# A change to a kernel

A Trainium2 kernel in Tile. Each change is traced through the code before it is run; then its result is given, and at the end why.

## The inputs

From the reference program:

~~~python
D_MODEL = 1024
BATCH = 1
SEQ = 256
DEPTH = 1
MEM_LEN = 256
GDN_HEADS = 4
GDN_DK = 128
GDN_DV = 128
GDN_CONV = 4
GDN_CHUNK = 64
SB_HEADS = 8
SB_DH = 64
SB_QBLOCK = 128
MEM_HEADS = 4
MEM_DH = 128
N_BRANCHES = 3
N_EXPERTS = 32
TOP_K = 4
D_FF = D_MODEL
SWIGLU_LIMIT = 7.0
SWIGLU_ALPHA = 1.702
MOE_BLOCK = 128
LN_EPS = 1e-5
NORM_EPS = 1e-6
DEEPNORM_ALPHA = (2 * DEPTH) ** 0.25
DEEPNORM_BETA = (8 * DEPTH) ** -0.25
GDN_QK = GDN_HEADS * GDN_DK
GDN_V = GDN_HEADS * GDN_DV
SB_W = SB_HEADS * SB_DH
MEM_W = MEM_HEADS * MEM_DH
GDN_CONV_CH = 2 * GDN_QK + GDN_V
IN_SIZES = (GDN_QK, GDN_QK, GDN_V, GDN_V, GDN_HEADS, GDN_HEADS, SB_W, SB_W, SB_W, MEM_W, N_BRANCHES * D_MODEL)
D_IN = sum(IN_SIZES)
kernel_name = 'hybrid_gdn_stickbreak_memxattn_moe_deepnorm'
_drawn_inputs = setup_inputs
def setup_inputs(seed: int = 0) -> dict:
    key = jax.random.key(seed)
    ks = jax.random.split(key, 24)
    f32 = jnp.float32
    nrm = lambda k, shape, scale: jax.random.normal(k, shape, f32) * scale
    dt = jnp.exp(jax.random.uniform(ks[5], (DEPTH, GDN_HEADS), f32, np.log(1e-3), np.log(1e-1)))
    return {
        'x': nrm(ks[0], (BATCH, SEQ, D_MODEL), 1.0),
        'mem': nrm(ks[1], (BATCH, MEM_LEN, D_MODEL), 1.0),
        'w_in': nrm(ks[2], (DEPTH, D_MODEL, D_IN), D_MODEL ** -0.5),
        'w_conv': nrm(ks[3], (DEPTH, GDN_CONV, GDN_CONV_CH), GDN_CONV ** -0.5),
        'a_log': jnp.log(jax.random.uniform(ks[4], (DEPTH, GDN_HEADS), f32, 1.0, 16.0)),
        'dt_bias': dt + jnp.log(-jnp.expm1(-dt)),
        'gdn_norm_w': 1.0 + nrm(ks[6], (DEPTH, GDN_DV), 0.01),
        'w_mem_kv': nrm(ks[7], (DEPTH, D_MODEL, 2 * MEM_W), D_MODEL ** -0.5),
        'w_p_gdn': nrm(ks[8], (DEPTH, GDN_V, D_MODEL), GDN_V ** -0.5),
        'w_p_sb': nrm(ks[9], (DEPTH, SB_W, D_MODEL), SB_W ** -0.5),
        'w_p_mem': nrm(ks[10], (DEPTH, MEM_W, D_MODEL), MEM_W ** -0.5),
        'w_o': nrm(ks[11], (DEPTH, D_MODEL, D_MODEL), D_MODEL ** -0.5 * DEEPNORM_BETA),
        'ln1_g': 1.0 + nrm(ks[12], (DEPTH, D_MODEL), 0.01),
        'ln1_b': nrm(ks[13], (DEPTH, D_MODEL), 0.01),
        'w_router': nrm(ks[14], (DEPTH, D_MODEL, N_EXPERTS), D_MODEL ** -0.5),
        'b_router': nrm(ks[15], (DEPTH, N_EXPERTS), 0.01),
        'w_gate_up': nrm(ks[16], (DEPTH, N_EXPERTS, D_MODEL, 2 * D_FF), D_MODEL ** -0.5),
        'b_gate_up': nrm(ks[17], (DEPTH, N_EXPERTS, 2 * D_FF), 0.01),
        'w_down': nrm(ks[18], (DEPTH, N_EXPERTS, D_FF, D_MODEL), D_FF ** -0.5 * DEEPNORM_BETA),
        'b_down': nrm(ks[19], (DEPTH, N_EXPERTS, D_MODEL), 0.01),
        'ln2_g': 1.0 + nrm(ks[20], (DEPTH, D_MODEL), 0.01),
        'ln2_b': nrm(ks[21], (DEPTH, D_MODEL), 0.01),
    }
def setup_inputs(seed=0):
    import zlib
    import numpy as np
    out = dict(_drawn_inputs(seed))
    spreads = {}
    factors = {'gdn_norm_w': 31.833,
     'ln1_g': 9.48,
     'ln1_b': 17.524,
     'b_router': 37.821,
     'b_gate_up': 21.418,
     'b_down': 41.865,
     'ln2_g': 200.0,
     'ln2_b': 191.577,
     'mem': 3.528,
     'w_mem_kv': 3.499,
     'w_p_mem': 3.706}
    for name, (base, spread) in spreads.items():
        noise = np.random.default_rng([zlib.crc32(name.encode()), seed]).standard_normal(out[name].shape)
        drawn = base * np.exp(spread * noise) if base else spread * noise
        out[name] = jnp.asarray(drawn.astype(out[name].dtype))
    for name, factor in factors.items():
        out[name] = (out[name] * factor).astype(out[name].dtype)
    return out
~~~

## The kernel

This version passes the check below. Parts that the changes do not touch are left out, as marked.

~~~python
import math
from contextlib import ExitStack
import concourse.bass as bass
import concourse.tile as tile
from concourse import mybir
from concourse._compat import with_exitstack
F32 = mybir.dt.float32
F32R = mybir.dt.float32r
I32 = mybir.dt.int32
U32 = mybir.dt.uint32
AF = mybir.ActivationFunctionType
OP = mybir.AluOpType
AX = mybir.AxisListType
PSUM = bass.MemoryType.PSUM
P = 128
T = 256
D = 1024
KT = D // P
NE = 32
CAP = 64
NRAW, NHL, NA, NB, XB, IFAT, LPP, Y1, Y2, Y3, SG, MG = 3, 3, 4, 3, 1, 13, 1, 3, 3, 3, 4, 2
# ... lines 22 to 26 left out
def tile_layer(ctx, tc, x, xT, memT, w_in, w_convT, a_log, dt_bias, gdn_norm_w, w_mem_kv, w_p_gdn, w_p_sb,
# ... lines 28 to 34 left out
    const = ctx.enter_context(tc.tile_pool(name="const", bufs=1))
    mo = ctx.enter_context(tc.tile_pool(name="moec", bufs=1))
    smal = ctx.enter_context(tc.tile_pool(name="smal", bufs=2))
    wraw = ctx.enter_context(tc.tile_pool(name="wraw", bufs=1))
    def ctile(shape, name, dt=F32, pool=const, tag=None, padded=None):
        return pool.tile(shape, dt, name=name, tag=tag or name, padded_shape=padded)
    V = {}
# ... lines 42 to 57 left out
    lp = ctx.enter_context(tc.tile_pool(name="lp", bufs=1))
    whl = ctx.enter_context(tc.tile_pool(name="whl", bufs=1))
# ... lines 60 to 69 left out
    def turn(pool, tag, n, shape, name, dt=F32, **kw):
        i = used.get(tag, 0)
        used[tag] = i + 1
        return pool.tile(shape, dt, name=name, tag=f"{tag}{i % n}", **kw)
    class Piece:
        def __init__(self, src, name, by="c", load=True):
            _, self.k, self.c = src.shape
            self.name, self.by, self.parts = name, by, []
            raw = turn(wraw, "raw", NRAW, [P, 2048], name)
# ... lines 79 to 81 left out
        def split(self):
# ... lines 83 to 86 left out
            hl = turn(whl, "hl", NHL, [P, 2, k, c], f"{self.name}s{h}", F32R, padded_shape=[P, 2, k, 1024 // k])
            nc.scalar.copy(hl[:, 0], src)
            V["split"] = nc.vector.tensor_tensor(hl[:, 1], src, hl[:, 0].bitcast(F32), OP.subtract)
            self.parts.append(hl)
        def cols(self, k, c0, c1):
            if self.by == "k":
                hl, k = self.parts[k * 2 // self.k], k % (self.k // 2)
            elif self.by == "c":
# ... lines 95 to 101 left out
    def split_to(src, hi, lo, name, nsplit, eng):
        raw = turn(wraw, "raw", NRAW, [P, 2048], name).rearrange("p (k c) -> p k c", c=T)
        st = KT // nsplit
        for q in range(nsplit):
            ks = slice(q * st, (q + 1) * st)
            eng.dma_start(raw[:, ks], src[:, ks])
            nc.scalar.copy(hi[:, ks], raw[:, ks])
            nc.vector.tensor_tensor(lo[:, ks], raw[:, ks], hi[:, ks].bitcast(F32), OP.subtract)
    def split_ps(ps, hi, lo):
        nc.scalar.copy(hi, ps)
        nc.vector.tensor_tensor(lo, ps, hi.bitcast(F32), OP.subtract)
    xh = ctile([P, KT, T], "xh", F32R, pool=lp)
    xl = ctile([P, KT, T], "xl", F32R, pool=lp)
    X = (xh, xl)
    def first_pieces(wsrc):
        xr = turn(wraw, "raw", NRAW, [P, KT, T], "xT")
        w = Piece(wsrc[:, :, 0:256], "wq0", load=False)
        hl = [turn(whl, "hl", NHL, [P, 2, KT, P], f"wq0s{h}", F32R) for h in range(2)]
        w.parts = hl
        xsrc = kview(xT)
        for q in range(4):
            ks = slice(2 * q, 2 * q + 2)
            nc.sync.dma_start(xr[:, ks], xsrc[:, ks])
            nc.sync.dma_start(w.raw[:, ks], wsrc[:, ks])
            for raw, hi, lo in ((xr[:, ks], xh[:, ks], xl[:, ks]),
                                (w.raw[:, ks, 0:P], hl[0][:, 0, ks], hl[0][:, 1, ks]),
                                (w.raw[:, ks, P:2 * P], hl[1][:, 0, ks], hl[1][:, 1, ks])):
                order(nc.scalar.copy(hi, raw), phase["load"])
                nc.vector.tensor_tensor(lo, raw, hi.bitcast(F32), OP.subtract)
# ... lines 131 to 143 left out
    ident = sel_mask("ident", [([[-1, P]], 0, 1, OP.is_equal)], const)
# ... lines 145 to 173 left out
    nc.gpsimd.tensor_tensor(ring[64], blk64, m32, OP.subtract)
    nc.gpsimd.tensor_tensor(m32, m32, m16, OP.subtract)
    nc.gpsimd.tensor_tensor(m16, m16, m8, OP.subtract)
    ring[32], ring[16] = m32, m16
    def chunks(name, full):
        m = ctile([P, 64], name, pool=ac)
        nc.gpsimd.tensor_tensor(m, full[:, 0:64], full[:, 64:P], OP.add)
        return m
    identc = chunks("identc", ident)
    trc = chunks("trc", triu64)
    stri64 = ctile([P, 64], "stri64", pool=ac)
    nc.gpsimd.tensor_tensor(stri64, trc, identc, OP.subtract)
    mneg = ctile([P, 64], "mneg", pool=ac)
    nc.gpsimd.tensor_scalar(mneg, trc, -NEG, NEG, op0=OP.mult, op1=OP.add)
# ... lines 188 to 212 left out
    def proj_T(xs, evac, name, n=KT, nm=2):
# ... lines 214 to 222 left out
    def proj_tok(xs, name, pc):
        def run(w):
# ... lines 225 to 227 left out
            for i in range(2):
                tsl = slice(i * P, (i + 1) * P)
                yield from acc3(ps[:, i * T:(i + 1) * T], lambda k: (xs[0][:, k, tsl], xs[1][:, k, tsl]),
                                lambda k: w.cols(k, 0, 256), KT)
            nc.scalar.copy(V[name][:, :, 256 * pc:256 * pc + 256], ps.rearrange("p (i c) -> p i c", i=2))
        return run
    def evac_to(dst, pc):
        def f(g, ps):
            nc.scalar.copy(dst[:, 2 * pc:2 * pc + 2, :].rearrange("p a b -> p (a b)"), ps)
        return f
    def z_evac(pc):
        def f(g, ps):
            if pc == 0:
                V["z"] = ctile([P, 4, T], "z", pool=wk, tag="sv")
            evac_to(V["z"], pc)(g, ps)
        return f
    def conv_evac(b, pc, cs, name):
        def evac(g, ps):
            for j in range(2):
# ... lines 247 to 250 left out
                nc.scalar.activation(dst, src, AF.Copy, scale=wcv[:, ct, 3:4])
                for sh in (1, 2, 3):
                    nc.vector.scalar_tensor_tensor(dst[:, sh:], src[:, :T - sh], wcv[:, ct, 3 - sh:4 - sh],
                                                   dst[:, sh:], op0=OP.mult, op1=OP.add)
# ... lines 255 to 266 left out
    ysb = ctile([P, 2, 4, T], "ysb", F32R, pool=lp)
# ... lines 268 to 270 left out
    def ab_piece(w):
        ps = psl("ps_ab")
        yield from acc3(ps[:, :T], lambda k: w.cols(k, 0, P), lambda k: (xh[:, k, :], xl[:, k, :]), KT)
        V["gabT"] = tmp.tile([P, T], F32, name="gabT", tag="t2", padded_shape=[P, 2 * T])
        nc.vector.tensor_copy(V["gabT"][0:8, :], ps[0:8, :T])
    def ab_post():
        yield
        ps = psl("ps_abt")
        for i in range(2):
            nc.tensor.transpose(ps[:, i * 8:(i + 1) * 8], V["gabT"][0:8, i * P:(i + 1) * P], ident[0:8, 0:8])
        ab3 = ps[:, :16].rearrange("p (i c) -> p i c", i=2)
        act(beta, ab3[:, :, 4:8], AF.Sigmoid)
        nc.vector.tensor_tensor(ga, ab3[:, :, 0:4], dtb[:, None, :].to_broadcast([P, 2, 4]), OP.add)
        yield
    CH = (slice(0, 64), slice(64, 128))
    def bc8(m):
        return m[:, None, :].to_broadcast([P, 8, 64])
    def gdn_chain():
# ... lines 289 to 292 left out
        act(spa, spa, AF.Ln, bias=one_c)
        nc.vector.tensor_scalar(spb, ga, 0.0, None, op0=OP.max)
        nc.vector.tensor_tensor(spa, spa, spb, OP.add)
        act(alog, alog, AF.Exp)
        gdec = ctile([P, 2, 4], "gdec", pool=wk)
        nc.vector.scalar_tensor_tensor(gdec, spa, -1.0, alog[:, None, :].to_broadcast([P, 2, 4]),
# ... lines 299 to 315 left out
        nc.vector.tensor_tensor(ekd, gcl[:, :, 4:8], ngc, OP.add)
# ... lines 317 to 322 left out
        for i in range(2):
            ps = psl(f"ps_gcb{i}")
            p3 = ps.rearrange("p (h t) -> p h t", h=4)
            for h in range(4):
                nc.tensor.matmul(p3[:, h, :], gdec[:, i, h:h + 1].to_broadcast([P, P]), triu64, start=True, stop=True)
            act(egb[:, i], p3, AF.Exp)
            for rows in CH:
                nc.vector.tensor_tensor(decT[rows, 4 * i:4 * i + 4, :], p3[rows, :, rows],
                                        mneg[rows, None, :].to_broadcast([64, 4, 64]), OP.add)
            yield
        nc.vector.tensor_tensor(decT, decT, ngc.rearrange("p i h -> p (i h)")[:, :, None].to_broadcast([P, 8, 64]), OP.add)
        act(decT, decT, AF.Exp)
        ps = psl("ps_bb")
        p3 = ps.rearrange("p (g t) -> p g t", g=8)
        for g in range(8):
            for rows in CH:
                nc.tensor.matmul(p3[rows, g, :], beta[rows, g // 4, g % 4:g % 4 + 1].to_broadcast([64, 64]),
                                 identc[rows, :], start=True, stop=True)
# ... lines 341 to 343 left out
        for src, kq, nm in ((ck, 0, "k"), (cq, 1, "q")):
            for hp in range(2):
# ... lines 346 to 353 left out
                act(rsf, ps, AF.Ln, bias=eps6)
                if kq:
                    act(rsf, rsf, AF.Exp, scale=-0.5, bias=lnq)
                else:
                    act(rsf, rsf, AF.Exp, scale=-0.5)
# ... lines 359 to 367 left out
        for i in range(2):
            ps = psl(f"ps_kt{i}")
            p3 = ps.rearrange("p (h t) -> p h t", h=4)
            for h in range(4):
                nc.tensor.transpose(p3[:, h, :], KQ[:, i, h, 0, :], ident)
            for h in range(4):
                nc.scalar.activation(Kp[:, i, h, :], p3[:, h, :], AF.Copy, scale=bege[:, i, h:h + 1])
# ... lines 375 to 378 left out
            for h in range(4):
                nc.tensor.transpose(p3[:, h, :], cv[:, h, i * P:(i + 1) * P], ident)
# ... lines 381 to 383 left out
        for i in range(2):
# ... lines 385 to 387 left out
            for h in range(4):
                for rows in CH:
                    nc.tensor.matmul(p4[rows, h], KQ[:, i, h, 0, rows], KQ[:, i, h, :, rows], start=True, stop=True)
            gs = slice(4 * i, 4 * i + 4)
            for rows in CH:
                nc.vector.tensor_tensor(B[rows, i, :, rows], p4[rows, :, 0, :], dbT[rows, gs, :], OP.mult)
            nc.vector.tensor_tensor(atT[:, gs, :], p4[:, :, 1, :], decT[:, gs, :], OP.mult)
# ... lines 395 to 400 left out
        def bc4(m):
            return m[:, None, :].to_broadcast([P, 4, P])
        YB = ctile([P, 2, 4, P], "YB", pool=wk1, tag="ck")
        A_ = ctile([P, 2, 4, P], "A", pool=wk1, tag="cq")
        def solve_steps(i):
            def t4(tag):
                return sv_pool.tile([P, 4, P], F32, name=f"{tag}{i}", tag=tag)
            def turned(dst, src, name):
                ps = psl(name)
                p3 = ps.rearrange("p (h t) -> p h t", h=4)
                for h in range(4):
                    nc.tensor.transpose(p3[:, h, :], src[:, h, :], ident)
                nc.scalar.copy(dst, p3)
                return dst
            A = turned(A_[:, i], B[:, i], f"ps_A{i}")
            NB, NA = t4("nB"), t4("nA")
# ... lines 417 to 419 left out
            nc.gpsimd.tensor_tensor(Y, bc4(ident), NB, OP.subtract)
            yield
            N2B, N2A = t4("n2B"), t4("n2A")
            nc.scalar.copy(N2B, mm4(f"pN2B{i}", NA, NB))
# ... lines 424 to 426 left out
            nc.scalar.copy(N4A, mm4(f"pN4A{i}", N2B, N2A))
            Yn = t4("y1")
            nc.vector.tensor_tensor(Yn, Y, mm4(f"pX{i}", N2A, Y), OP.add)
# ... lines 430 to 432 left out
            nc.vector.tensor_tensor(Yn, Y, mm4(f"pY{i}", N4A, Y), OP.add)
            Y = Yn
            yield
            for size, tg in ((16, "y1"), (32, "y0"), (64, "")):
# ... lines 437 to 439 left out
                G = t4("n2A")
                nc.scalar.copy(G, mm4(f"pG{size}{i}", UA, Y))
                yield
                Yn = t4(tg) if tg else YB[:, i]
                nc.vector.tensor_tensor(Yn, Y, mm4(f"pY{size}{i}", YA, G), OP.subtract)
# ... lines 445 to 450 left out
        for i in range(2):
            nc.scalar.copy(u[:, i], mm4(f"pu{i}", YB[:, i], Vp[:, i]))
# ... lines 453 to 456 left out
        for n in range(4):
            yield
            i, r0 = n // 2, 64 * (n % 2)
            rows = slice(r0, r0 + 64)
            if n == 0:
                vn = u[:, 0]
            else:
                ps = psl(f"ps_v{n}")
                p3 = ps.rearrange("p (h t) -> p h t", h=4)
                for h in range(4):
                    nc.tensor.matmul(p3[rows, h, :], wT[:, i, h, rows], S[:, h, :], start=True, stop=True)
                vn = sbp.tile([P, 4, P], F32, name=f"vn{n}", tag="rec", bufs=3)
                nc.vector.tensor_tensor(vn[rows], u[rows, i], p3[rows], OP.subtract)
# ... lines 470 to 472 left out
            for h in range(4):
                if n:
                    nc.tensor.matmul(p3[:, h, :], S[:, h, :], qg[:, i, h, rows], start=True, stop=False)
                nc.tensor.matmul(p3[:, h, :], vn[rows, h, :], atT[rows, 4 * i + h, :], start=(n == 0), stop=True)
            nc.scalar.copy(oT[:, :, n * 64:(n + 1) * 64], p3)
            if n < 3:
                ps = psl(f"ps_s{n}")
                p3 = ps.rearrange("p (h t) -> p h t", h=4)
                for h in range(4):
                    nc.tensor.matmul(p3[:, h, :], kd[rows, i, h, :], vn[rows, h, :], start=True, stop=True)
# ... lines 483 to 485 left out
                else:
                    for h in range(4):
                        nc.vector.scalar_tensor_tensor(S2[:, h, :], S[:, h, :], egb[:, i, h, r0 + 63:r0 + 64],
                                                       p3[:, h, :], op0=OP.mult, op1=OP.add)
# ... lines 490 to 492 left out
        for hp in range(2):
# ... lines 494 to 501 left out
            act(rsf, ps, AF.Ln, scale=1.0 / 128, bias=eps6)
            act(rsf, rsf, AF.Exp, scale=-0.5)
            nc.vector.scalar_tensor_tensor(o2, o2, nw, rs, op0=OP.mult, op1=OP.mult)
    def sb_pair(hp):
# ... lines 506 to 508 left out
        for s0, t0, zc in ((0, 0, slice(0, T)), (P, P, slice(T, T + P))):
            for j in range(2):
                nc.tensor.matmul(pz[j][:, zc], skT[CH[j], hp, s0:s0 + P], sqT[CH[j], hp, t0:T], start=True, stop=True)
        for j in range(2):
            nc.scalar.activation(z[:, j, :], pz[j][:, :384], AF.Copy, scale=isc)
# ... lines 514 to 516 left out
        act(e, e, AF.Ln, bias=one_c)
        sp = e
        nc.vector.scalar_tensor_tensor(sp, z, 0.0, e, op0=OP.max, op1=OP.add)
        sb = stri[:, None, :].to_broadcast([P, 2, P])
# ... lines 521 to 524 left out
        nc.scalar.copy(hi, sp)
        nc.vector.tensor_tensor(lo, sp, hi.bitcast(F32), OP.subtract)
        w = z
        for _ in range(Y1):
# ... lines 529 to 531 left out
        for n, v in enumerate((hi, lo)):
            nc.tensor.matmul(p3, trilo, v[:, :, 0:T], start=(n == 0), stop=False)
        for n, v in enumerate((hi, lo)):
            nc.tensor.matmul(p3[:, :, P:T], ones_r, v[:, :, T:T + P], start=False, stop=(n == 1))
        nc.vector.tensor_tensor(w[:, :, 0:T], z[:, :, 0:T], p3, OP.subtract)
        ps1 = psl(f"ps_i1{hp}")
        p3 = ps1[:, :T].rearrange("p (j t) -> p j t", j=2)
        for n, v in enumerate((hi, lo)):
            nc.tensor.matmul(p3, trilo, v[:, :, T:T + P], start=(n == 0), stop=(n == 1))
        nc.vector.tensor_tensor(w[:, :, T:T + P], z[:, :, T:T + P], p3, OP.subtract)
# ... lines 542 to 546 left out
        for _ in range(Y2):
            yield
        py = psl(f"ps_y{hp}")
        for s_, t0, wc in ((0, 0, slice(0, T)), (1, P, slice(T, T + P))):
# ... lines 551 to 556 left out
    def staggered(gens, depth, gap):
        gens, live, wait = list(gens), [], 0
        while gens or live:
            if gens and len(live) < depth and wait <= 0:
                live.append(gens.pop(0))
# ... lines 562 to 570 left out
        yield from staggered([sb_pair(hp) for hp in range(4)], 2, SG)
        V["sb"] = True
    msc = 128 ** -0.5
    def mem_head(h):
        ps = psl(f"ps_ms{h}")
# ... lines 576 to 579 left out
        nc.vector.tensor_reduce(mx, p3, AX.X, OP.max)
# ... lines 581 to 583 left out
        for i in range(2):
            act(pe[:, i, :], p3[:, i, :], AF.Exp, scale=msc, bias=mx[:, i:i + 1],
# ... lines 586 to 589 left out
        for _ in range(Y3):
# ... lines 591 to 593 left out
        for i in range(2):
            for m in range(2):
                nc.tensor.transpose(pt3[:, m, i * P:(i + 1) * P], pe[:, i, m * P:(m + 1) * P], ident)
        pT = sbz.tile([P, 2, T], F32, name=f"pT{h}", tag="spl", bufs=1, padded_shape=[P, 2, 768])
        nc.scalar.copy(pT, pt3)
# ... lines 599 to 601 left out
        py = psl(f"ps_my{h}")
# ... lines 603 to 609 left out
        yield from staggered([mem_head(h) for h in range(4)], 2, MG)
    mh = ctile([P, KT, T], "mh", F32R, pool=lp)
    ml = ctile([P, KT, T], "ml", F32R, pool=lp)
    def gdn_out():
        oT = V["oT"]
        yg = ctile([P, 2, 4, T], "yg", F32R, pool=lp, tag="mq")
        for hp in range(2):
            sg = tmp2(f"sgz{hp}")
            hs = slice(2 * hp, 2 * hp + 2)
# ... lines 619 to 623 left out
        V["mixT"] = ctile([P, KT, T], "mixT", pool=lp, tag="mix")
        dump("oT", oT)
    gts = {}
    def gate_tile(key):
        n = 4 * key[0] + 2 * key[1] + key[2]
        if n in (6, 7):
            if n == 6:
                V["gx"] = V["ew"].tile([P, 2, 2, T], F32, name="gate6", tag="xg", bufs=XB)
            return V["gx"][:, n - 6]
        tag, bufs = {4: ("el", 2), 5: ("el", 2), 10: ("el", 2), 11: ("el", 2)}.get(n, ("e3", 3))
        return V["ew"].tile([P, 2, T], F32, name=f"gate{n}", tag=tag, bufs=bufs)
# ... lines 635 to 639 left out
    def wp_run(b, hb):
        def evac(half, ps):
            mixT = V["mixT"]
            d0 = 4 * hb + 2 * half
            ds_ = slice(d0, d0 + 2)
            p3 = ps.rearrange("p (a t) -> p a t", a=2)
            g2 = gts[b, hb, half]
            if b == 0:
                nc.vector.tensor_tensor(mixT[:, ds_, :], p3, g2, OP.mult)
            else:
                nc.vector.tensor_tensor(g2, p3, g2, OP.mult)
                (nc.vector if b == 2 else nc.gpsimd).tensor_tensor(mixT[:, ds_, :], mixT[:, ds_, :], g2, OP.add)
            if b == 2:
                if "mx" not in V:
                    V["mx"] = [ctile([P, KT, T], nm, F32R, pool=lp, tag=tg) for nm, tg in (("mxh", "mq"), ("mxl", "ysb"))]
                split_ps(mixT[:, ds_, :], V["mx"][0][:, ds_, :], V["mx"][1][:, ds_, :])
        def run(w):
            yield from proj_T(V[f"y{b}"], evac, f"p{b}{hb}", n=4, nm=4)(w)
        return run
    l1T = ctile([P, 2, KT], "l1T", pool=mo)
    gW = ctile([P, KT, NE], "gW", pool=mo)
    c1 = ctile([P, NE], "c1", pool=mo)
    c0 = ctile([P, NE], "c0", pool=mo)
# ... lines 663 to 675 stand in the diff
        order(nc.vector.tensor_reduce(gbs[:, 0, :], gW.rearrange("p k e -> p e k"), AX.X, OP.add), V["split"])
        order(nc.vector.tensor_reduce(gbs[:, 1, :], bW.rearrange("p k e -> p e k"), AX.X, OP.add), V["split"])
        for _ in range(4):
            yield
        ps_c = psl("ps_c01")
        nc.tensor.matmul(ps_c[:, 0:2 * NE], ones, gbs.rearrange("p a e -> p (a e)"), start=True, stop=True)
        nc.scalar.copy(c1, ps_c[:, 0:NE])
        nc.vector.tensor_tensor(c0, ps_c[:, NE:2 * NE], brt, OP.add)
        yield
    mhalf = ccol(-0.5, "mhalf", pool=mo)
    iot = ctile([P, P], "iot", pool=mo)
    nc.gpsimd.iota(iot.rearrange("p (a b) -> p a b", a=2), pattern=[[0, 2], [1, 64]], base=1, channel_multiplier=0,
                   allow_small_or_imprecise_dtypes=True)
    if cap < 64:
        nc.gpsimd.memset(iot[:, cap:64], 1e6)
        nc.gpsimd.memset(iot[:, 64 + cap:128], 1e6)
    ioe = ctile([P, NE], "ioe", pool=mo)
    nc.gpsimd.iota(ioe, pattern=[[1, NE]], base=0, channel_multiplier=0, allow_small_or_imprecise_dtypes=True)
    G = ctile([P, 2, NE], "G", pool=mo)
    sel = ctile([P, 2, NE], "sel", pool=mo)
    rank = ctile([P, 2, NE], "rank", pool=mo)
    slots = {}
    cnt = [0]
# ... lines 699 to 709 left out
    def up_piece(e, k, reg=None):
        gu = w_gate_up[e:e + 1] if reg is None else w_gate_up[bass.ds(reg, 1)]
        return etile(gu[:, k * P:(k + 1) * P, :].rearrange("a p c -> p a c"), f"wu{e}_{k}")
    def down_piece(e, k, reg=None):
        dn = w_down[e:e + 1] if reg is None else w_down[bass.ds(reg, 1)]
        return etile(dn[:, k * 2 * P:(k + 1) * 2 * P, :].rearrange("o (a p) c -> p (o a) c", p=P), f"wd{e}_{k}",
                     2 if (e, k) == (nexp - 1, 3) else 1)
    WU, WD = {}, {}
    plan = []
    for e in range(nexp + 1):
        if e < nexp:
            plan += [(WU, up_piece, e, k) for k in range(KT)]
        if e > 0:
            plan += [(WD, down_piece, e - 1, k) for k in range(4)]
    def load_next():
        dst, fn, e, k = plan.pop(0)
        dst.setdefault(e, []).append(fn(e, k))
    def end_gdn():
        gdn.close()
        V["x1p"] = ctx.enter_context(tc.tile_pool(name="x1p", bufs=1, side="right"))
        wA = ctx.enter_context(tc.tile_pool(name="wA", bufs=1, side="right", reuse_waits="tile"))
        V["x1"] = ctile([P, 2, D], "x1", pool=V["x1p"])
        nc.gpsimd.dma_start(V["x1"], x.rearrange("(i p) d -> p i d", p=P))
# ... lines 733 to 735 left out
        def f():
            chains.append(chain())
# ... lines 738 to 748 left out
    def piece(src, name, run, before=None, after=None, **kw):
        pieces.append((src, name, run, before, after, kw))
    def in_cols(c0, n=256):
        return kview(w_in)[:, :, c0:c0 + n]
    for b, (nm, cs) in enumerate((("q", cq), ("k", ck), ("v", cv))):
        for pc in range(2):
            piece(in_cols(512 * b + 256 * pc), f"w{nm}{pc}", proj_T(X, conv_evac(b, pc, cs, nm), f"{nm}{pc}"),
# ... lines 756 to 759 left out
        yield from gdn_chain()
        end_gdn()
    piece(in_cols(2048, P), "wab", ab_piece, by="all", after=start(gdn_and_end))
    for nm, cc, dst in (("sq", 2056, sqT), ("sk", 2568, skT)):
        for pc in range(2):
            piece(in_cols(cc + 256 * pc), f"w{nm}{pc}", proj_T(X, evac_to(dst, pc), f"{nm}{pc}"))
    for pc in range(2):
        piece(in_cols(3080 + 256 * pc), f"wsv{pc}", proj_tok(X, "sv", pc), by="k", after=start(sb_chain) if pc else None)
    for pc in range(2):
        piece(in_cols(3592 + 256 * pc), f"wmq{pc}", proj_T(X, evac_to(mqT, pc), f"mq{pc}"),
              before=(lambda: split_to(kview(memT), mh, ml, "memT", 1, nc.sync)) if pc == 0 else None)
    for pc in range(2):
        piece(kview(w_mem_kv)[:, :, 256 * pc:256 * pc + 256], f"wmk{pc}",
              proj_T((mh, ml), evac_to(mkT, pc), f"mk{pc}"), after=start(mem_chain) if pc else None)
    for pc in range(2):
        piece(kview(w_mem_kv)[:, :, 512 + 256 * pc:768 + 256 * pc], f"wmv{pc}", proj_tok((mh, ml), "mv", pc),
              by="k", after=(lambda: V.update(mv_done=True)) if pc else None)
    def begin_gates():
        drain()
        table("sigmoid_and_others")
        gdn_out()
        attn.close()
        V["mo2"] = mo2 = ctx.enter_context(tc.tile_pool(name="mo2", bufs=1, reuse_waits="tile"))
# ... lines 783 to 796 stand in the diff
    for pc in range(2):
        piece(in_cols(1536 + 256 * pc), f"wz{pc}", proj_T(X, z_evac(pc), f"z{pc}"), after=begin_gates if pc else None)
    def gate_pieces(b, hb):
        for pc in range(2):
            piece(in_cols(4104 + 1024 * b + 512 * hb + 256 * pc), f"wg{b}{hb}{pc}",
                  proj_T(X, gate_evac((b, hb, pc)), f"g{b}{hb}{pc}"))
    def branch_piece(b, hb, **kw):
        piece(kview((w_p_gdn, w_p_sb, w_p_mem)[b])[:, :, 512 * hb:512 * hb + 512], f"wp{b}{hb}", wp_run(b, hb), **kw)
    for hb in range(2):
        gate_pieces(0, hb)
        branch_piece(0, hb)
    gate_pieces(1, 0)
    gate_pieces(1, 1)
    gate_pieces(2, 0)
    branch_piece(1, 0)
    gate_pieces(2, 1)
    pieces[-1] = pieces[-1][:4] + (lambda: free("xh", "xl"),) + pieces[-1][5:]
    branch_piece(1, 1)
    branch_piece(2, 0)
    branch_piece(2, 1, after=lambda: open_tail())
    def fetch(i):
        if i >= len(pieces):
# ... lines 819 to 821 left out
        src, name, run, before, after, kw = pieces[i]
        if before:
            before()
        w = Piece(src, name, **kw)
# ... lines 826 to 829 left out
    lg = ctile([P, 2, NE], "lg", pool=mo)
    mx8 = ctile([P, 2, 8], "mx8", pool=mo)
    ix8 = ctile([P, 2, 8], "ix8", U32, pool=mo)
    bst = ctile([P, 2, 4, 6], "bst", pool=mo)
    def ln_finish(bs, i, name):
        mv = smal.tile([P, 2], F32, name=f"mv{name}{i}", tag="mv")
        nc.vector.bn_aggr(mv, bs)
        rs = smal.tile([P, 3], F32, name=f"rs{name}{i}", tag="rsl")
        nc.vector.tensor_scalar(rs[:, 0:1], mv[:, 1:2], 1e-5, None, op0=OP.add)
# ... lines 839 to 842 left out
    def open_tail():
        dump("mixT", V["mixT"])
        table("natural_log_exp_and_others")
        V["rT"] = [V["ew"].tile([P, 2, T], F32, name=f"rT{pc}", tag=("e3", "e3", "e3", "el")[pc],
                                bufs=(3, 3, 3, 2)[pc]) for pc in range(4)]
        free("sq", "mix")
    def some_expert_loads(n):
        for _ in range(n):
# ... lines 851 to 854 left out
    def out_transpose(i, pc):
        x1 = V["x1"]
        tsl = slice(i * P, (i + 1) * P)
        pt = psl(f"ps_xt{i}{pc}")
        p3 = pt[:, :T].rearrange("p (k t) -> p k t", k=2)
        for k in range(2):
            nc.tensor.transpose(p3[:, k, :], x1[:, i, (2 * pc + k) * P:(2 * pc + k + 1) * P], ident)
        nc.scalar.copy(V["rT"][pc][:, :, tsl], p3)
        rmm.append((i, pc))
    def logits_mm(i, pc):
        if pc == 0:
            psr[i] = psm.tile([P, 512], F32, name=f"ps_r{i}", tag=f"r{i}", bufs=1)
        for k in (2 * pc, 2 * pc + 1):
            nc.tensor.matmul(psr[i][:, :NE], V["rT"][pc][:, k % 2, i * P:(i + 1) * P], gW[:, k, :], start=(k == 0),
                             stop=(k == KT - 1))
    def out_piece(pc):
        def run(w):
            x1 = V["x1"]
            for i in range(2):
                tsl = slice(i * P, (i + 1) * P)
                ps = pmm(f"ps_wo{i}{pc}")[:, :T]
                half = 0
                for _ in acc3(ps, lambda k: (V["mx"][0][:, k, tsl], V["mx"][1][:, k, tsl]), lambda k: w.cols(k, 0, T), KT):
                    yield
                    if half == 0:
                        while rmm:
                            logits_mm(*rmm.pop(0))
                        while trans:
                            out_transpose(*trans.pop(0))
                    half += 1
                v = x1[:, i, T * pc:T * (pc + 1)]
                nc.vector.scalar_tensor_tensor(v, v, ALPHA, ps, op0=OP.mult, op1=OP.add)
# ... lines 887 to 892 left out
    def router():
        while trans:
            while rmm:
                logits_mm(*rmm.pop(0))
            out_transpose(*trans.pop(0))
        nmr[0] = ln_finish(bst[:, 0], 0, "a")
        nmr[1] = ln_finish(bst[:, 1], 1, "a")
        while rmm:
            logits_mm(*rmm.pop(0))
        for i in range(2):
            l = lg[:, i, :]
            nc.vector.scalar_tensor_tensor(l, c1, nmr[i][0], psr[i][:, :NE], op0=OP.mult, op1=OP.add)
            nc.vector.scalar_tensor_tensor(l, l, nmr[i][1], c0, op0=OP.mult, op1=OP.add)
            nc.vector.max(mx8[:, i, :], l)
            nc.vector.max_index(ix8[:, i, :], mx8[:, i, :], l)
            oh4 = smal.tile([P, 4, NE], F32, name=f"oh{i}", tag="oh")
            nc.vector.tensor_tensor(oh4, ioe[:, None, :].to_broadcast([P, 4, NE]),
                                    ix8[:, i, 0:4, None].to_broadcast([P, 4, NE]), OP.is_equal)
            nc.vector.tensor_reduce(sel[:, i, :], oh4.rearrange("p k e -> p e k"), AX.X, OP.add)
    def gates_of():
        for i in range(2):
            nm = smal.tile([P, 1], F32, name=f"nm{i}", tag="nm")
            nc.gpsimd.tensor_scalar(nm, mx8[:, i, 0:1], -1.0, None, op0=OP.mult)
            ex = smal.tile([P, NE], F32, name=f"ex{i}", tag="ex")
            act(ex, lg[:, i, :], AF.Exp, bias=nm)
            sm = smal.tile([P, 1], F32, name=f"gs{i}", tag="gs")
            nc.vector.scalar_tensor_tensor(G[:, i, :], ex, 1.0, sel[:, i, :], op0=OP.mult, op1=OP.mult, accum_out=sm)
            nc.vector.reciprocal(sm, sm)
            nc.vector.tensor_scalar(G[:, i, :], G[:, i, :], sm, None, op0=OP.mult)
    def x1_norm():
        x1 = V["x1"]
        for i in range(2):
            nm, rs = nmr[i]
            nb = smal.tile([P, 1], F32, name=f"nb{i}", tag="nb")
            nc.gpsimd.tensor_tensor(nb, nm, rs, OP.mult)
            for h in range(2):
                v = x1[:, i, 512 * h:512 * h + 512]
                nc.scalar.activation(v, v, AF.Identity, scale=rs, bias=nb)
    cur = fetch(0)
    for i, (src, name, run, before, after, kw) in enumerate(pieces):
        nxt = fetch(i + 1)
        for n, _ in enumerate(run(cur)):
            if nxt is not None and n == 1 and nxt.by != "all":
                nxt.split()
            step()
# ... lines 938 to 944 stand in the diff
    nc.tensor.matmul(ps[:, NE:2 * NE], stri, sel[:, 1, :], start=True, stop=False)
    nc.tensor.matmul(ps[:, NE:2 * NE], ones, sel[:, 0, :], start=False, stop=True)
    p3 = ps[:, :2 * NE].rearrange("p (i e) -> p i e", i=2)
    nc.vector.scalar_tensor_tensor(rank, p3, 1.0, sel, op0=OP.add, op1=OP.mult)
    x1_norm()
    pmms.close()
    table("sigmoid_and_others")
    phase["load"] = None
    psy = ctx.enter_context(tc.tile_pool(name="psy", bufs=1, space=PSUM, reuse_waits="tile"))
# ... lines 954 to 960 stand in the diff
    def gather(e, rcol):
        g2 = ew.tile([P, 2, 2, 64], F32, name=f"g2_{e}", tag="g2")
        nc.vector.tensor_tensor(g2, iot[:, None, None, :64].to_broadcast([P, 2, 2, 64]),
                                rcol[:, :, :, None].to_broadcast([P, 2, 2, 64]), OP.is_equal)
        xg = ew.tile([P, KT, 2, 64], F32, name=f"xg_{e}", tag="xg", bufs=XB)
        XG[e] = xg[:, :, 0, :]
        if e != "o":
            XG[e + 1] = xg[:, :, 1, :]
        for q in range(2):
            ps = psg.tile([P, 4, P], F32, name=f"ps_xg{e}{q}", tag=("misc", "o")[q])
            for k in range(4):
                d = 4 * q + k
                for i in range(2):
                    nc.tensor.matmul(ps[:, k, :], x1[:, i, d * P:(d + 1) * P], g2[:, i].rearrange("p a b -> p (a b)"),
                                     start=(i == 0), stop=(i == 1))
            for k in range(4):
                d = 4 * q + k
                dst = xg[:, d].rearrange("p a b -> p (a b)")
                g, b = l1T[:, 0, d:d + 1], l1T[:, 1, d:d + 1]
                if k % 2 == 0:
# ... lines 981 to 996 stand in the diff
        nc.vector.tensor_scalar(g, pg, 7.0, None, op0=OP.min)
        nc.vector.tensor_scalar(l, pl, 7.0, -7.0, op0=OP.min, op1=OP.max)
        act(s, g, AF.Sigmoid, scale=1.702)
# ... lines 1000 to 1041 stand in the diff
                else:
# ... lines 1043 to 1066 stand in the diff
        ps = psg.tile([P, 512], F32, name="ps_mx", tag="misc")
        nc.tensor.transpose(ps[:1, :P], rmx, ident)
        rm1 = smal.tile([1, 1], F32, name="rm1", tag="rm1")
        nc.vector.tensor_reduce(rm1, ps[:1, :P], AX.X, OP.max)
        rmi = smal.tile([1, 1], I32, name="rmi", tag="rmi", bufs=1)
        nc.vector.tensor_copy(rmi, rm1)
        return rmi
    def further_slots():
        ring, c0 = slots["ring"], cnt[0]
        slots["ring"], cnt[0] = [ring[(c0 + j) % len(ring)] for j in range(8)], 0
        ecur = ctile([P, 1], "ecur", pool=mo2)
        nc.vector.memset(ecur, 0.0)
        rk = ctile([P, 2, NE], "rk", pool=mo2)
        nc.vector.tensor_scalar(rk, rank, -float(cap), None, op0=OP.add)
        i4 = ew.tile([P, 4, NE], F32, name="o_i4", tag="o_i4", bufs=1)
        nc.vector.tensor_tensor(i4, ident.rearrange("p (c e) -> p c e", e=NE), ioe[:, None, :].to_broadcast([P, 4, NE]),
# ... lines 1083 to 1088 stand in the diff
                nc.vector.tensor_scalar(oh, ioe, ecur, None, op0=OP.is_equal)
                here = ew.tile([P, 1], F32, name="o_he", tag="o_he", bufs=1)
                nc.vector.tensor_tensor(here, row, ecur, OP.is_equal)
                rc = ew.tile([P, 2], F32, name="o_rc", tag="o_rc", bufs=1)
                gc = ew.tile([P, 2], F32, name="o_gc", tag="o_gc", bufs=1)
                for src, dst in ((rk, rc), (G, gc)):
# ... lines 1095 to 1110 stand in the diff
        slots["ring"], cnt[0] = ring, c0
    for e in range(nexp + 1):
        load(e)
        if e == IFAT:
            load(e + 1)
# ... lines 1116 to 1122 stand in the diff
            residual(e - 5)
# ... lines 1124 to 1135 stand in the diff
        for h in range(2):
            nc.vector.bn_stats(bs[:, h, :], yps[i][h])
        nm, rs = ln_finish(bs, i, "b")
        nb = smal.tile([P, 1], F32, name=f"nbo{i}", tag="nb")
        V["nb"] = nc.vector.tensor_tensor(nb, nm, rs, OP.mult)
        fin.append((nm, rs, nb))
    for i in range(2):
        nm, rs, nb = fin[i]
        for h in range(2):
            hs = slice(512 * h, 512 * h + 512)
            v = x1[:, i, hs]
            if i == h:
                nc.scalar.activation(v, yps[i][h], AF.Identity, scale=rs, bias=nb)
                eng = nc.gpsimd if i == 0 else nc.vector
                order(eng.tensor_tensor(v, v, ln2[:, 0, hs], OP.mult), V["pow"] if i == 0 else V["nb"])
                eng.tensor_tensor(v, v, ln2[:, 1, hs], OP.add)
            else:
                order(nc.vector.scalar_tensor_tensor(v, yps[i][h], nm, ln2[:, 0, hs], op0=OP.add, op1=OP.mult), V["nb"])
                nc.vector.scalar_tensor_tensor(v, v, rs, ln2[:, 1, hs], op0=OP.mult, op1=OP.add)
            nc.sync.dma_start(out[i * P:(i + 1) * P, hs], v)
NAMES = ("x", "xT", "memT", "w_in", "w_convT", "a_log", "dt_bias", "gdn_norm_w", "w_mem_kv", "w_p_gdn", "w_p_sb",
         "w_p_mem", "w_o", "ln1_g", "ln1_b", "ln1_T", "w_router", "b_router", "w_gate_up", "b_gate_up", "w_down",
         "b_down", "ln2_g", "ln2_b")
def layout(inputs):
# ... lines 1160 to 1164 left out
    a["ln1_T"] = np.ascontiguousarray(np.stack([a["ln1_g"], a["ln1_b"]]).reshape(2, KT, P).transpose(2, 0, 1))
# ... lines 1166 to 1179 left out
~~~

## The check

Each version is built for the chip and then run in the instruction-level simulator with its race detector on. The run must end, and the outputs must be finite and agree with the reference within bounds. A version can fail by a data race, a semaphore race, a deadlock, NaN or inf, wrong values, a read of memory that it has not written, or a refusal by the build. The simulator fills memory that was never written with NaN and refuses most reads of bytes that still belong to an earlier tile. Tile gives a tile its slot at its first write; tiles of one tag take their slots in the order in which the code first writes them, while other ready work may be reordered; a deadlock over slots is found when the kernel is built. The race detector takes semaphore waits and drains, with what follows from them, as order. Queue order serves between TensorE's matmuls and transposes, except in the row-tile case below; on another engine it does not order a compute instruction's write after an earlier compute instruction's read, whatever the distance. It also counts as data races, when nothing orders them, two engines on one PSUM bank and 32-partition quadrant, reads included; two matmuls from different row tiles of one tiling mode into one bank and quadrant; and two Pool instructions in which different Q7 cores both read or both write the same 16 partitions, the cores being counted from each operand's start partition. A wait on an engine's compute instruction covers its earlier compute instructions. Most reads of SBUF or PSUM bytes last written under another tensor's name are refused, padding included.

## Change 1, to the kernel above

~~~diff
--- before.py
+++ after.py
@@ -663,13 +663,18 @@
     def router_consts():
         ew = V["ew"]
         wr = ew.tile([P, KT, NE], F32, name="wr", tag="g2")
-        bW = ew.tile([P, KT, NE], F32, name="bW", tag="gg")
+        bW = ew.tile([P, KT, NE], F32, name="bW", tag="g2")
         gbs = ew.tile([P, 2, NE], F32, name="gbs", tag="o_pr", bufs=1)
         brt = ew.tile([P, NE], F32, name="brt", tag="o_oh", bufs=1)
         nc.gpsimd.dma_start(wr, w_router.rearrange("(k p) e -> p k e", p=P))
         nc.gpsimd.dma_start(brt, bcast_rows(b_router))
         nc.gpsimd.dma_start(l1T, ln1_T)
-        for _ in range(12):
+        for _ in range(8):
+            yield
+        bias, braw = V["bias"], V["braw"]
+        nc.scalar.copy(bias, braw)
+        nc.vector.tensor_tensor(bias[64:P], braw[64:P], bias[64:P].bitcast(F32), OP.subtract)
+        for _ in range(4):
             yield
         nc.gpsimd.tensor_tensor(gW, wr, l1T[:, 0, :, None].to_broadcast([P, KT, NE]), OP.mult)
         nc.gpsimd.tensor_tensor(bW, wr, l1T[:, 1, :, None].to_broadcast([P, KT, NE]), OP.mult)
@@ -783,14 +788,19 @@
         V["ew"] = ctx.enter_context(tc.tile_pool(name="ew", bufs=2, reuse_waits="tile"))
         wB = ctx.enter_context(tc.tile_pool(name="wB", bufs=1, reuse_waits="tile"))
         slots["ring"] += [(wB, f"w{i}") for i in range(NB)] + [(lp, "mh"), (lp, "ml")]
-        V["bgu"] = bgu = ctile([P, 512], "bgu", pool=mo2)
-        V["brow"] = brow = ctile([P, 512], "brow", pool=mo2)
-        for c in range(4):
-            nc.gpsimd.dma_start(bgu[32 * c:32 * c + 32, :], b_gate_up[:, 512 * c:512 * c + 512])
-        for h in range(2):
-            nc.gpsimd.dma_start(brow[32 * h:32 * h + 32, :], b_down[:, 512 * h:512 * h + 512])
+        V["lnr"] = lnr = ctile([32, P], "lnr", pool=mo2)
         for n, v in enumerate((ln1_g, ln1_b, ln2_g, ln2_b)):
-            nc.gpsimd.dma_start(brow[64 + 2 * n:66 + 2 * n, :], v.rearrange("(h c) -> h c", h=2))
+            nc.gpsimd.dma_start(lnr[8 * n:8 * n + 8, :], v.rearrange("(q c) -> q c", q=8))
+        V["braw"] = turn(wraw, "raw", NRAW, [P, 2048], "braw")[:, :1536].rearrange("p (t c) -> p t c", t=3)
+        for r in range(4):
+            rows, c = slice(32 * r, 32 * r + 32), r % 2
+            nc.gpsimd.dma_start(V["braw"][rows, 0:2, :],
+                                b_gate_up.rearrange("e (t c f) -> c e t f", t=2, c=2)[c])
+            nc.gpsimd.dma_start(V["braw"][rows, 2, :], b_down[:, 512 * c:512 * c + 512])
+        V["bias"] = ctile([P, 3, 512], "bias", F32R, pool=mo2)
+        V["brs"] = brs = ctile([P, NE, 2], "brs", pool=mo2)
+        for c in range(2):
+            nc.gpsimd.tensor_tensor(brs[:, :, c], ident[:, 32 * c:32 * c + 32], ident[:, 64 + 32 * c:96 + 32 * c], OP.add)
         chains.append(router_consts())
     def free(*tags):
         slots["ring"] += [(lp, t) for t in tags]
@@ -938,7 +948,7 @@
         if after:
             after()
         cur = nxt
-    x1, bgu, brow, mo2, ew = [V[n] for n in ("x1", "bgu", "brow", "mo2", "ew")]
+    x1, bias, brs, lnr, mo2, ew = [V[n] for n in ("x1", "bias", "brs", "lnr", "mo2", "ew")]
     router()
     ps = psl("ps_rk")
     nc.tensor.matmul(ps[:, 0:NE], stri, sel[:, 0, :], start=True, stop=True)
@@ -954,7 +964,7 @@
     psg = ctx.enter_context(tc.tile_pool(name="psg", bufs=1, space=PSUM, reuse_waits="tile"))
     slots["ring"] += [(wraw, f"raw{i}") for i in range(NRAW)] + [(whl, f"hl{i}") for i in range(NHL)] + [(lp, "mq"), (lp, "ysb")]
     yps = [[psy.tile([P, 512], F32, name=f"y{i}{dh}", tag=f"y{i}{dh}") for dh in range(2)] for i in range(2)]
-    XG, ACT, GC = {}, {}, {}
+    XG, ACT, SEL, YO = {}, {}, {}, {}
     def load(e):
         while plan and plan[0][2] <= e - (plan[0][0] is WD):
             load_next()
@@ -981,16 +991,18 @@
                     nc.scalar.activation(dst, ps[:, k, :], AF.Identity, scale=g, bias=b)
                 else:
                     nc.vector.tensor_scalar(dst, ps[:, k, :], g, b, op0=OP.mult, op1=OP.add)
-    def gemm1(e, bias, rc, gc):
+    def gemm1(e, sel, between=None):
         pg = psg.tile([P, 512], F32, name=f"pg{e}", tag="glu")
         pl = psg.tile([P, 512], F32, name=f"pl{e}", tag="lin")
+        for t, ps in enumerate((pg, pl)):
+            nc.tensor.matmul(ps, sel, bias[:, t, :], start=True, stop=False)
         outs = [(pg, 0), (pg, 1), (pl, 0), (pl, 1)]
-        for c, (ps, h) in enumerate(outs):
-            nc.tensor.matmul(ps[64 * h:64 * h + 64, :], *bias(c), start=True, stop=False)
         for k in range(KT):
             for c, (ps, h) in enumerate(outs):
                 nc.tensor.matmul(ps[64 * h:64 * h + 64, :], XG[e][:, k, :], WU[e][k][:, 512 * c:512 * c + 512],
                                  start=False, stop=(k == KT - 1))
+            if k == 0 and between:
+                between()
         g = ew.tile([P, 512], F32, name=f"eg{e}", tag="e3", bufs=3)
         s = ew.tile([P, 512], F32, name=f"es{e}", tag="e3", bufs=3)
         l = ew.tile([P, 512], F32, name=f"el{e}", tag="el")
@@ -1000,42 +1012,48 @@
         nc.vector.scalar_tensor_tensor(l, l, 1.0, g, op0=OP.add, op1=OP.mult)
         nc.vector.tensor_tensor(l, l, s, OP.mult)
         ACT[e] = l
-        GC[e] = (rc, gc)
-    def gemm2(e, bias):
-        rc, gc = GC[e]
-        gg = ew.tile([P, 2, P], F32, name=f"gg{e}", tag="gg")
-        for i in range(2):
-            nc.vector.tensor_scalar(gg[:, i, :], iot, rc[i], gc[i], op0=OP.is_equal, op1=OP.mult)
+    def gemm2(e, sel, rc, gates):
         pt = psg.tile([P, 4, P], F32, name=f"pt{e}", tag="misc")
         for j in range(4):
             nc.tensor.transpose(pt[:, j, :], ACT[e][:, j * P:(j + 1) * P], ident)
         aT = ew.tile([P, 4, 2, 64], F32, name=f"aT{e}", tag="e3", bufs=3)
         nc.scalar.copy(aT.rearrange("p j a b -> p j (a b)"), pt)
-        pq = psg.tile([P, 4, P], F32, name=f"pq{e}", tag="misc")
-        for i in range(2):
-            nc.tensor.transpose(pq[:, i, :], gg[:, i, :], ident)
-        gT = ew.tile([P, 2, P], F32, name=f"gT{e}", tag="gT", bufs=1)
-        nc.vector.tensor_copy(gT, pq[:, :2, :])
+        pq = psg.tile([P, 512], F32, name=f"pq{e}", tag="misc")
+        gg = ctile([P, 2, P], f"gg{e}", pool=mo, tag="gW")
+        nc.vector.tensor_tensor(gg, iot[:, None, :].to_broadcast([P, 2, P]), rc[:, :, None].to_broadcast([P, 2, P]),
+                                OP.is_equal)
+        for i in range(2):
+            nc.tensor.transpose(pq[:, i * P:(i + 1) * P], gg[:, i, :], ident)
+        for i in range(2):
+            nc.tensor.matmul(pq[:, T:T + 1], gg[:, i, :], gates[i], start=(i == 0), stop=(i == 1), skip_group_check=True)
         po = psg.tile([P, 512], F32, name=f"po{e}", tag="o")
-        for h in range(2):
-            nc.tensor.matmul(po[64 * h:64 * h + 64, :], *bias(h), start=True, stop=False)
+        nc.tensor.matmul(po, sel, bias[:, 2, :], start=True, stop=False)
+        gT = ew.tile([P, 2, P], F32R, name=f"gT{e}", tag="gT", bufs=1)
+        nc.vector.tensor_copy(gT.rearrange("p i t -> p (i t)"), pq[:, :T])
+        gs = ew.tile([P, 1], F32, name=f"gs{e}", tag="gs")
+        nc.vector.tensor_copy(gs, pq[:, T:T + 1])
         for ft in range(8):
             for h in range(2):
                 nc.tensor.matmul(po[64 * h:64 * h + 64, :], aT[:, ft % 4, ft // 4, :],
                                  WD[e][ft // 2].rearrange("p (a c) -> p a c", a=2)[:, ft % 2, 512 * h:512 * h + 512],
                                  start=False, stop=(ft == 7))
-        o = ew.tile([P, 512], F32, name=f"eo{e}", tag="e3", bufs=3)
-        nc.scalar.copy(o, po)
-        for i in range(2):
-            for h in range(2):
-                nc.tensor.matmul(yps[i][h], gT[64 * h:64 * h + 64, i, :], o[64 * h:64 * h + 64, :], start=(e == 0),
-                                 stop=(e == nexp - 1), skip_group_check=True)
+        oh = ew.tile([P, 512], F32R, name=f"oh{e}", tag="e3", bufs=3)
+        ol = ew.tile([P, 512], F32R, name=f"ol{e}", tag="e3", bufs=3)
+        nc.scalar.activation(oh, po, AF.Copy, scale=gs)
+        nc.vector.scalar_tensor_tensor(ol, po, gs, oh.bitcast(F32), op0=OP.mult, op1=OP.subtract)
+        YO[e] = (gT, oh, ol)
+    def scatter(e):
+        gT, oh, ol = YO.pop(e)
+        for n, o in enumerate((oh, ol)):
+            for i in range(2):
+                for h in range(2):
+                    nc.tensor.matmul(yps[i][h], gT[64 * h:64 * h + 64, i, :], o[64 * h:64 * h + 64, :],
+                                     start=(e == 0 and n == 0), stop=(e == nexp - 1 and n == 1), skip_group_check=True)
     def residual(h):
         hs = slice(512 * h, 512 * h + 512)
         res = [ew.tile([P, 512], F32, name=f"res{i}{h}", tag="e3", bufs=3) for i in range(2)]
         for n in range(2):
-            ps = psg.tile([P, 512], F32, name=f"ps_ln{h}{n}", tag="misc")
-            nc.tensor.matmul(ps, *ln_row(n, h), start=True, stop=True)
+            ps = ln_row(n, h, f"ps_ln{h}{n}")
             for i in range(2):
                 if n == 0:
                     nc.vector.scalar_tensor_tensor(res[i], x1[:, i, hs], ALPHA, ps, op0=OP.mult, op1=OP.mult)
@@ -1043,24 +1061,23 @@
                     nc.vector.scalar_tensor_tensor(res[i], ps, ALPHA, res[i], op0=OP.mult, op1=OP.add)
         for i in range(2):
             nc.tensor.matmul(yps[i][h], ident, res[i], start=False, stop=False, skip_group_check=True)
-    def ln_row(n, h):
-        r = 64 + 2 * n + h
-        return ident[64:72, r:r + 1].to_broadcast([8, P]), brow[64:72, :]
+    def ln_row(n, h, name):
+        ps = psg.tile([P, 512], F32, name=name, tag="misc")
+        for q in range(4):
+            r = 8 * n + 4 * h + q
+            nc.tensor.matmul(ps[:, q * P:(q + 1) * P], ident[0:32, r:r + 1].to_broadcast([32, P]), lnr, start=True,
+                             stop=True, skip_group_check=True)
+        return ps
     def ln2_rows():
         ln2 = wpool_tile("ln2").rearrange("p (n d) -> p n d", n=2)
         for h in range(2):
             for n in range(2):
-                ps = psg.tile([P, 512], F32, name=f"ps_l2{h}{n}", tag="misc")
-                nc.tensor.matmul(ps, *ln_row(2 + n, h), start=True, stop=True)
-                nc.scalar.copy(ln2[:, n, 512 * h:512 * h + 512], ps)
+                nc.scalar.copy(ln2[:, n, 512 * h:512 * h + 512], ln_row(2 + n, h, f"ps_l2{h}{n}"))
         return ln2
-    def rcol(e):
-        return [rank[:, i, e:e + 1] for i in range(2)]
-    def bias_rows(t, e):
-        def f(c):
-            r = slice(32 * c, 32 * c + 32)
-            return ident[r, 32 * c + e:32 * c + e + 1].to_broadcast([32, 64]), t[r, :]
-        return f
+    def spread(halves, name):
+        sel = smal.tile([P, P], F32R, name=name, tag="oh")
+        nc.gpsimd.tensor_copy(sel.rearrange("p (c s) -> p c s", c=2), halves[:, :, None].to_broadcast([P, 2, 64]))
+        return sel
     def largest_count():
         rmx = smal.tile([P, 1], F32, name="rmx", tag="rmx")
         nc.vector.tensor_reduce(rmx, rank.rearrange("p i e -> p (i e)"), AX.X, OP.max)
@@ -1083,6 +1100,8 @@
                                 OP.mult)
         row = ctile([P, 1], "orow", pool=mo2)
         nc.vector.tensor_reduce(row, i4, AX.XY, OP.add)
+        half = ctile([P, 2], "ohalf", pool=mo2)
+        nc.vector.tensor_reduce(half, brs.rearrange("p e c -> p c e"), AX.X, OP.add)
         with tc.For_i(0, -(-T // cap) - 1, 1):
             with tc.For_i(0, nexp, 1) as er:
                 oh = ew.tile([P, NE], F32, name="o_oh", tag="o_oh", bufs=1)
@@ -1095,16 +1114,15 @@
                     pr = ew.tile([P, 2, NE], F32, name="o_pr", tag="o_pr", bufs=1)
                     nc.vector.tensor_tensor(pr, src, oh[:, None, :].to_broadcast([P, 2, NE]), OP.mult)
                     nc.vector.tensor_reduce(dst, pr, AX.X, OP.add)
-                def bias(t):
-                    def f(c):
-                        r = slice(32 * c, 32 * c + 32)
-                        return here[r, 0:1].to_broadcast([32, 64]), t[r, :]
-                    return f
+                zo = ew.tile([P, 2], F32, name="o_zo", tag="o_zo", bufs=1)
+                nc.vector.tensor_scalar(zo, half, here, None, op0=OP.mult)
+                osel = spread(zo, "osel")
                 WU["o"] = [up_piece("o", k, er) for k in range(KT)]
                 gather("o", rc[:, :, None].to_broadcast([P, 2, 2]))
-                gemm1("o", bias(bgu), [rc[:, i:i + 1] for i in range(2)], [gc[:, i:i + 1] for i in range(2)])
+                gemm1("o", osel)
                 WD["o"] = [down_piece("o", k, er) for k in range(4)]
-                gemm2("o", bias(brow))
+                gemm2("o", osel, rc, [gc[:, i:i + 1] for i in range(2)])
+                scatter("o")
                 nc.vector.tensor_scalar(ecur, ecur, 1.0, None, op0=OP.add)
             nc.vector.memset(ecur, 0.0)
             nc.vector.tensor_scalar(rk, rk, -float(cap), None, op0=OP.add)
@@ -1116,7 +1134,10 @@
         if e < nexp:
             if e % 2 == 0:
                 gather(e, rank[:, :, e:e + 2])
-            gemm1(e, bias_rows(bgu, e), rcol(e), [G[:, i, e:e + 1] for i in range(2)])
+            SEL[e] = spread(brs[:, e, :], f"sel{e}")
+            gemm1(e, SEL[e], (lambda: scatter(e - 2)) if e > 1 else None)
+        else:
+            scatter(e - 2)
         if e == 1:
             gates_of()
         if e in (5, 6):
@@ -1124,12 +1145,13 @@
         if e == nexp - 1:
             ln2 = ln2_rows()
         if e:
-            gemm2(e - 1, bias_rows(brow, e - 1))
+            gemm2(e - 1, SEL[e - 1], rank[:, :, e - 1], [G[:, i, e - 1:e] for i in range(2)])
         if e == 2:
             rmi = largest_count()
         if e == IFAT:
             with tc.If(nc.values_load(rmi[0:1, 0:1], min_val=0, max_val=T) > cap):
                 further_slots()
+    scatter(nexp - 1)
     fin = []
     for i in range(2):
         bs = smal.tile([P, 2, 6], F32, name=f"bsb{i}", tag="bs")
~~~

### Trace

1. Hunks in order.
 - `router_consts`: `bW` moves from tag `gg` to `g2`; after eight yields, `bias` (F32R, [128,3,512]) is filled from `braw`, with a residual in rows 64 to 127.
 - `begin_gates`: `bgu` and `brow` go; `lnr` [32,128], `braw` (a `raw` turn), `bias` and `brs` [128,32,2] come.
 - The unpack line and the dict names change: `GC` becomes `SEL` and `YO`.
 - `gemm1`: one 128-row bias matmul per PSUM tile, and a `between` callback after k = 0.
 - `gemm2`: `gg` in `mo` tag `gW`; gate sums in `pq[:, 256]`; `gT` F32R (tag `gT`, bufs=1); `oh` and `ol` in `e3` (bufs=3). The `yps` matmuls move into `scatter`.
 - `ln_row` makes four matmuls with K=32; `spread` fills `sel` in `smal` tag `oh`.
 - `further_slots` adds `half`, `zo`, `osel` and a `scatter("o")`.
 - Main loop: `scatter(e - 2)` inside `gemm1(e)`, and `scatter(nexp - 1)` after the loop.

2. Do `wr` and `bW` fit in `g2`? `ew` has bufs=2, each tile is 256 fp32 per partition, and `gather`'s `g2_` tiles are 2·2·64 = 256 too. `wr` is read by the products that write `gW` and `bW`, and `bW` by the second reduction, before `gather(0)` is written. This closes.

3. Are the bias values right? `braw` rows 32r hold half c = r % 2, so rows 0-31 and 64-95 are half 0 and the others half 1. `nc.scalar.copy(bias, braw)` rounds all rows, then rows 64-127 become raw minus rounded. `brs[:, e, c]` adds ident columns 32c+e and 64+32c+e, which selects the rounded row and its remainder. `spread` repeats each half 64 times, so output rows 0-63 take half 0 and rows 64-127 half 1. `bias[:, t, :]` with t = 0, 1 gives gate and linear, and t = 2 gives down. The DMA source `[c]` of "c e t f" is [32,2,512], matching `[rows, 0:2, :]`. All rows are written under `braw` before the copy. Values close.

4. Operands: `spread` and the `brs` addition are on Pool with SBUF only. The copy and the `tensor_tensor` on `bias` are SBUF. `oh` and `ol` read one PSUM input, `po`. Matmuls pair F32R with F32R (`sel` with `bias`, `gT` with `oh`/`ol`) or F32 with F32. `ln_row` uses partitions 0-31 on both sides. No refusal is seen here.

5. `pq`: the two transposes fill columns 0-255, then the column 256 group starts with `start=(i == 0)`. The Trainium skill's PSUM page says that such a start clears bits of the bank but no data, so the transposed columns stay. The second matmul finds the bit of column 256 set and adds. The copies to `gT` and `gs` are on VectorE and Tile orders them after TensorE on the bank. This closes.

6. `yps` start: `scatter(0)` runs in iteration 2 and has `start` only for n = 0, once per separate bank `y{i}{dh}`. The residuals at e = 5, 6 add with start=False afterwards. Row tile h goes only to bank column h, so two row tiles do not meet in a bank. The last scatter, for 31, comes before `bn_stats`. This closes.

7. Slots in the plain loop. Iteration e writes `e3` tiles in the order eg(e), es(e), aT(e-1), oh(e-1), ol(e-1). With three slots, take e = 4: eg4 = s0, es4 = s1, aT3 = s2, oh3 reuses s0, ol3 reuses s1. Iteration 5: `scatter(3)` is called in `gemm1(5)` after k = 0, before eg5 (s2) and es5 (s0). So oh3 is released by earlier code. `gT4` is written in `gemm2(4)` in iteration 5, also after `scatter(3)`. At e = 5 and 6 the residual tiles come after the scatter as well. At e = 32 the `else` calls `scatter(30)` before `gemm2(31)`. The plain loop closes.

8. What is pending at e == IFAT == 13? `gemm1(13)` calls `scatter(11)`. Then `gemm2(12)` writes gT12, oh12 and ol12, and sets `YO[12]`. The next statement touching them is `scatter(12)` in `gemm1(14)`. Between the two stands `with tc.If(... > cap): further_slots()`.

9. Inside the block, what slots are asked for? `gemm1("o")` writes `ego` and `eso`, both `e3`. Of three slots, oh12 and ol12 hold two; `ego` takes the third (aT12's). `eso` then needs a slot: `ego` is read by later work that itself needs `eso` (the sigmoid output), and oh12 is freed only by `scatter(12)`. Even past that, `gemm2("o")` writes `gTo` in tag `gT` with bufs=1, held by gT12 until `scatter(12)`.

10. Could `scatter(12)` be moved ahead of the block? It is written after it, and it accumulates into the same `yps` banks as `scatter("o")` inside the block, so the tracked write-after-write dependence places it after the block. The block is also scheduled as one unit that outer instructions cannot interleave. `YO.pop("o")` touches only the block's own entry, and no line in `further_slots` or before the `If` drains `YO[12]`; the parts of it shown contain no other scatter. The old code had the `yps` matmuls inside `gemm2(12)`, so nothing was pending there.

11. Does the input decide it? The `If` is traced and scheduled whatever the value of `rmi`, and slots are assigned at build. So the cycle is found on every run: the block waits for a slot of `e3` and `gT`, whose release waits for a matmul behind the block.

12. Remaining places. `osel` in tag `oh` (two slots) takes sel12's slot, already done with, while sel13 stays live, so that closes. `gg` in tag `gW` is released within each `gemm2`. `braw` holds a `raw` slot until the eighth yield of the chain; the count of steps per piece rests on left-out lines and gives no verdict.

13. Weighing: the arithmetic and the flags close, and no refusal by operand is found. The one fault is certain on every schedule: tiles of expert 12 stay live over the overflow block, which needs the same slots. The forecast is a deadlock over slots, found when the kernel is built.

Verdict before the run: it deadlocks (chance of passing: 4 in 100).

### Result

The version deadlocked.

~~~text
DeadlockException: Deadlock detected!
Tile ego_5818 (needed by I-5686, BassTileConditionalBlock from kernel.py::1152) is waiting for a slot of tag 'e3' of pool 'ew' (bufs=3); only 2 of that tag's slots are held (by oh12_5668, ol12_5669), but this control-flow block can't start until as many are free as its body uses.
Tile wd14_1_6026 (needed by I-6027, InstDMACopy from kernel.py::713) is waiting for a slot of tag 'hl1' of pool 'whl' (bufs=1); all of that tag's slots are held by wu14_0_5554.
Tile wd14_2_6028 (needed by I-6029, InstDMACopy from kernel.py::713) is waiting for a slot of tag 'hl2' of pool 'whl' (bufs=1); all of that tag's slots are held by wu14_1_5556.
Tile wd14_3_6030 (needed by I-6031, InstDMACopy from kernel.py::713) is waiting for a slot of tag 'mq' of pool 'lp' (bufs=1); all of that tag's slots are held by wu14_2_5558.
Tile wu16_0_6126 (needed by I-6127, InstDMACopy from kernel.py::713) is waiting for a slot of tag 'ysb' of pool 'lp' (bufs=1); all of that tag's slots are held by wu14_3_5560.
Tile wu16_1_6128 (needed by I-6129, InstDMACopy from kernel.py::713) is waiting for a slot of tag 'w0' of pool 'wA' (bufs=1); all of that tag's slots are held by wu14_4_5562.
Tile wu16_2_6130 (needed by I-6131, InstDMACopy from kernel.py::713) is waiting for a slot of tag 'w1' of pool 'wA' (bufs=1); all of that tag's slots are held by wu14_5_5564.
Tile wu16_3_6132 (needed by I-6133, InstDMACopy from kernel.py::713) is waiting for a slot of tag 'w2' of pool 'wA' (bufs=1); all of that tag's slots are held by wu14_6_5566.
Tile wu16_4_6134 (needed by I-6135, InstDMACopy from kernel.py::713) is waiting for a slot of tag 'w3' of pool 'wA' (bufs=1); all of that tag's slots are held by wu14_7_5568.
Tile wu16_5_6136 (needed by I-6137, InstDMACopy from kernel.py::713) is waiting for a slot of tag 'w0' of pool 'wB' (bufs=1); all of that tag's slots are held by wd13_0_5570.
[cut]
~~~

## Trying a fix

Step 9 found this fault: the block needs tag 'e3' for `ego_5818` (bufs=3), while `oh12_5668` and `ol12_5669` stay held for a scatter written after it. The repair must drain expert 12 before the `If`, which also frees `gT12`, and skip its later scatter.

~~~diff
--- before.py
+++ after.py
@@ -1136,5 +1136,5 @@
                 gather(e, rank[:, :, e:e + 2])
             SEL[e] = spread(brs[:, e, :], f"sel{e}")
-            gemm1(e, SEL[e], (lambda: scatter(e - 2)) if e > 1 else None)
+            gemm1(e, SEL[e], (lambda: scatter(e - 2)) if e - 2 in YO else None)
         else:
             scatter(e - 2)
@@ -1150,4 +1150,5 @@
             rmi = largest_count()
         if e == IFAT:
+            scatter(e - 1)
             with tc.If(nc.values_load(rmi[0:1, 0:1], min_val=0, max_val=T) > cap):
                 further_slots()
~~~

At e = 13 `scatter(12)` now precedes the block, so all three `e3` slots and the one `gT` slot can be free when it starts. `YO` then lacks 12, and iteration 14 passes no callback. Each expert is still scattered once and the start flags are unchanged. In tags `oh` and `el` only one of two slots stays held, by `sel13` and `el13`. The remaining risk is a later fault that the build error hid, in the F32R matmuls or numerics. Chance of passing: 84 in 100.

The patched version passed the check.

The pass confirms that draining expert 12 before the `If` removes the deadlock, and no second fault showed; the patched version was not run on a chip. The patch cures the fault for the check. It gives up the deferral of `scatter(12)` into `gemm1(14)`; the other experts keep theirs. The two edits were not run apart. The `else` branch's `scatter(e - 2)` stays unguarded, and would pop entry 12 twice if `nexp` were 14.

## Why change 1 failed

The message gives the deciding rule: this control-flow block cannot start until as many slots of tag `e3` are free as its body uses. The readers that would free the held slots are ordered after the block, so each waits for the other. In the earlier kernel the `yps` matmuls stood inside `gemm2`, so no tile of tags `e3` or `gT` was pending at the block.

On a chip. The build stops while the instructions are being ordered, so no program exists and nothing reaches a chip.

The trace in hindsight. Steps 8 to 11 decided it.

Step 9 is false in "`ego` takes the third" and "`eso` then needs a slot". The block takes no slot until as many are free as its body uses, so the message has `ego` itself waiting. The rest of the cause is the same.

The claim in step 9 that `gTo` also waits for gT12 follows from bufs=1, but the printed part of the message does not show it.

Step 10 is too wide in "nothing was pending there". In the earlier kernel too, `ACT[13]`, which is el13 in tag `el`, stays live over the block until `gemm2(13)`. That tag has two slots and the block's body writes only `elo` in it, so this hold did no harm. What was not pending was any tile of `e3` or `gT`.

Step 12 holds for `osel` in tag `oh`: the patched version passes with it there. Its `braw` doubt rested on left-out lines; the patched version passes with that code unchanged.

To carry over. When a change defers the last readers of pooled tiles to a later loop iteration, check every `tc.If` or loop block written between: tiles still pending there reduce the free slots of each tag, and the block starts only when its whole body's need is free.
